# A change to a kernel

A Trainium2 kernel in raw Bass. Each change is traced through the code before it is run; then its result is given, and at the end why.

## The inputs

From the reference program:

~~~python
D_MODEL = 1024
BATCH = 1
SEQ = 512
DEPTH = 2
MIX_WIDTH = D_MODEL
MLA_WIDTH = D_MODEL // 2
SGU_WIDTH = D_MODEL // 4
POOL_WIDTH = D_MODEL // 4
MLA_HEADS = 4
V_HEAD = MLA_WIDTH // MLA_HEADS
QK_NOPE = 64
QK_ROPE = 32
QK_HEAD = QK_NOPE + QK_ROPE
Q_LORA = D_MODEL // 4
KV_LORA = D_MODEL // 8
ROPE_THETA = 10000.0
Q_BLOCK = 128
SGU_HEADS = 4
SGU_HEAD_DIM = SGU_WIDTH // SGU_HEADS
CHUNK = 128
POOL_WINDOWS = (2, 4, 8, 16)
POOL_GROUPS = len(POOL_WINDOWS)
POOL_GROUP_DIM = POOL_WIDTH // POOL_GROUPS
IN_WIDTH = Q_LORA + KV_LORA + QK_ROPE + 2 * SGU_WIDTH + POOL_WIDTH
FFN_HIDDEN = -(-8 * D_MODEL // (3 * 256)) * 256
EPS = 1e-6
HG_HEADS = 4
HG_HEAD_DIM = 128
HG_DIM = HG_HEADS * HG_HEAD_DIM
GLA_HEADS = 4
GLA_DK = 64
GLA_DV = 128
GLA_KDIM = GLA_HEADS * GLA_DK
GLA_VDIM = GLA_HEADS * GLA_DV
GLA_RANK = 16
GLA_TAU = 16.0
LA_CHUNK = 64
NSA_HEADS = 8
NSA_KV_GROUPS = 2
NSA_REP = NSA_HEADS // NSA_KV_GROUPS
NSA_DH = 64
NSA_DIM = NSA_HEADS * NSA_DH
SLC_BLK = 64
def setup_inputs(seed=0):
    out = dict(first_inputs(seed))
    for name, value in second_inputs(seed + 1).items():
        if name != "x":
            out[name + "_2"] = value
    return out
def setup_inputs(seed=0):
    import zlib
    import numpy as np
    out = dict(_drawn_inputs(seed))
    spreads = {}
    factors = {'g_mix_norm': 3.57,
     'g_q_lat': 8.0,
     'g_kv_lat': 4.229,
     'g_q_head': 7.56,
     'g_k_head': 8.0,
     'g_sgu_v': 26.944,
     'b_spatial': 8.0,
     'g_out_mla': 6.026,
     'g_out_sgu': 8.0,
     'g_out_pool': 8.0,
     'g_ffn_norm': 6.457,
     'norm1_g_2': 4.216,
     'hg_lb_2': 8.0,
     'hg_norm_g_2': 44.994,
     'gla_b_2': 4.319,
     'gla_norm_g_2': 43.733,
     'cmp_pos_k_2': 157.688,
     'cmp_pos_v_2': 123.098,
     'cmp_w1_k_2': 10.016,
     'cmp_w2_k_2': 9.751,
     'norm2_g_2': 19.251,
     'final_norm_g_2': 25.788,
     'cmp_w1_v_2': 2.724}
    for name, (base, spread) in spreads.items():
        noise = np.random.default_rng([zlib.crc32(name.encode()), seed]).standard_normal(out[name].shape)
        drawn = base * np.exp(spread * noise) if base else spread * noise
        out[name] = __import__('jax').numpy.asarray(drawn.astype(out[name].dtype))
    for name, factor in factors.items():
        out[name] = (out[name] * factor).astype(out[name].dtype)
    return out
~~~

## The kernel

This version passes the check below. Parts that the changes do not touch are left out, as marked.

~~~python
import math
from contextlib import ExitStack
import numpy as np
import concourse.bass as bass
from concourse import mybir
F32 = mybir.dt.float32
F32R = mybir.dt.float32r
I32 = mybir.dt.int32
U32 = mybir.dt.uint32
ACT = mybir.ActivationFunctionType
ALU = mybir.AluOpType
AX_X = mybir.AxisListType.X
P = 128
T = 512
NT = T // P
D = 1024
ND = D // P
LAYERS = 2
EPS = 1e-6
NEG = -1e30
TILE = 1024
RING = 3
# ... lines 23 to 25 left out
FFN_TILES = 3 * FB
PER1 = MIX1_TILES + FFN_TILES
PER2 = MIX2_TILES + FFN_TILES
BASE2 = LAYERS * PER1
# ... lines 30 to 33 left out
def columns(spec):
    out, at = {}, 0
# ... lines 36 to 39 left out
CONST, NCONST = columns([
# ... lines 41 to 45 left out
PAR1, NPAR1 = columns([
# ... lines 47 to 51 left out
NPAR = max(NPAR1, NPAR2)
class Signal:
    def __init__(self, sem, per, start=0):
        self.sem, self.per, self.start = sem, per, start
    def __call__(self, n, k):
        return self.sem, n * self.per + (self.start + k)
def build(nc, xT, pos, wstream, params, const, outT):
    ctx = ExitStack()
    with ctx:
        def sb(name, shape, dt=F32):
            return ctx.enter_context(nc.sbuf_tensor(name, shape, dt))
        def signal(name, per, start=0):
            return Signal(ctx.enter_context(nc.semaphore(name)), per, start)
        def later(first, per):
            return Signal(first.sem, per, first.start + LAYERS * first.per)
        x = sb("x", [P, ND, T])
        ring = sb("ring", [P, RING, TILE])
        cst = sb("cst", [P, NCONST])
        par = sb("par", [P, NPAR])
# ... lines 71 to 73 left out
        lbt = sb("lbt", [P, 40])
# ... lines 75 to 90 left out
        bank = [ctx.enter_context(nc.psum_tensor(f"bank{i}", [P, T], F32)) for i in range(8)]
# ... lines 92 to 101 left out
        def C(name, rows=slice(0, P)):
            return cst[rows, CONST[name]]
# ... lines 104 to 117 left out
        m1 = {name: view(at, *dims) for name, at, dims in [
# ... lines 119 to 126 left out
        mix = h
        m2 = {}
        at = 0
# ... lines 130 to 150 left out
        ksl = rope2
# ... lines 152 to 158 left out
        early = [(act_hi[:, 8 + 4 * s:10 + 4 * s, :].rearrange("p a t -> p (a t)"),
# ... lines 160 to 168 left out
        usq = view(13312, ND, T)
        def weights1(s):
            return early[s] if s < 2 else (w_hi[:, s % 2, :], w_lo[:, s % 2, :])
# ... lines 172 to 180 left out
        BEFORE = 29
        BY_SCALAR = BEFORE
        EARLY = 6
        OWN = ZS + EARLY - BY_SCALAR
        MERGE = [("gate", n) for n in range(EARLY, 12)] + [("branch", n) for n in range(6)] + \
# ... lines 186 to 188 left out
        NMERGE = len(MERGE)
        GATE_TILE = (39, 42, 45, 46, 47, 48)
        HIDDEN_TILE = (40, 41, 43, 44)
        slot = [ctx.enter_context(nc.semaphore(f"weights_in_slot{r}")) for r in range(RING)]
        s_const = ctx.enter_context(nc.semaphore("constants_loaded"))
        s_x0 = [ctx.enter_context(nc.semaphore(f"x_loaded{i}")) for i in range(ND // 2)]
        s_pos = ctx.enter_context(nc.semaphore("positions_and_columns_loaded"))
        s_one = ctx.enter_context(nc.semaphore("one_laid"))
        s_par = signal("params_loaded", 16)
# ... lines 198 to 200 left out
        x_ready = signal("residual_block_ready", ND)
        n_sq = signal("norm_squares", ND)
# ... lines 203 to 210 left out
        u_ready = signal("mixer_input_block_ready", ND)
# ... lines 212 to 218 left out
        gate_s = signal("gate_scaled", FB, 3)
        act_v = signal("ffn_hidden_value", FB)
        act_w = signal("ffn_hidden_scaled", FB)
        act_h = signal("ffn_hidden_high", FB)
        h_h = signal("ffn_input_high", ND)
# ... lines 224 to 231 stand in the diff
        w2_split = later(w1_split, BY_SCALAR + NMERGE + ND)
        hn = signal("h_normed", ND)
        hh_t = signal("h_high_made", ND)
        hh_l = signal("h_low_ready", ND)
        wo_h = signal("w_out_input_high", ND)
        wo_r = signal("w_out_input_ready", ND)
        z_mm = signal("projection_product", 19)
        z_out = signal("projection_copied", 19)
        z_sq = signal("z1_squares", 4)
# ... lines 241 to 308 left out
        lb_s = ctx.enter_context(nc.semaphore("lower_bounds"))
        lb_e = ctx.enter_context(nc.semaphore("lower_bound_exps"))
# ... lines 311 to 381 left out
        def halves(a, m, which):
            return a.rearrange("p (g two m) -> p g two m", two=2, m=m)[:, :, which, :]
# ... lines 384 to 437 left out
        FREE2 = [(w2_split, k + 1) for k in range(BY_SCALAR)] + [(w2_l, 2 * k + 2) for k in range(ZS - BY_SCALAR)]
        for t in range(39, 49):
            FREE2.append((ch_mm, HIDDEN_TILE.index(t) + 1) if t in HIDDEN_TILE else
                         (w2_l, 2 * (ZS - BY_SCALAR + GATE_TILE.index(t)) + 2))
        FREE2 += [(w2_split, BY_SCALAR + i + 1) for i in range(NMERGE + ND)]
        assert len(FREE1) == MIX1_TILES and len(FREE2) == MIX2_TILES, (len(FREE1), len(FREE2))
        @block.sync
        def _(sp):
            def load(t, r):
                sp.dma_start(ring[:, r, :],
                             wstream[bass.ds(t, 1)].rearrange("a p n -> p (a n)")).then_inc(slot[r], 16)
            def params_in(n):
                sp.dma_start(par[:, :], params[bass.ds(n, 1)].rearrange("a p n -> p (a n)")).then_inc(s_par.sem, 16)
            def layer(l, nf, base, per, free):
                mix = len(free)
                def wait_product(t):
                    if t < 0:
                        sp.wait_ge(*w_split(nf, t + 1))
                    elif t < mix:
                        if free[t] == "pad":
                            sp.wait_ge(*tile_in(l, base, per, t))
                        else:
                            sem, k = free[t]
# ... lines 461 to 467 stand in the diff
                params_in(nf + 1)
                with sp.Fori(1, 11) as it:
# ... lines 470 to 485 stand in the diff
                    .then_inc(s_out, 16)
            sp.wait_ge(s_out, 16 * (ND // 2))
        @block.tensor
        def _(pe):
            def product(out, lhsT, rhs, start=True, stop=True):
                return pe.matmul(out, lhsT, rhs, start=start, stop=stop)
            ALL = slice(0, P)
            def token_sums(b, parts):
                for m in range(NT):
                    for i, (a, rows) in enumerate(parts):
                        last = product(b[:, m:m + 1], a[rows, m * P:m * P + P], C("ones", rows)[:, 0:1],
                                       i == 0, i == len(parts) - 1)
                return last
            def spread(b, r, rows=P):
                for m in range(NT):
                    last = product(b[0:rows, m * P:m * P + P], r[:, m:m + 1].broadcast_to([P, rows]), C("ident"))
                return last
            def norm_sum(n, parts):
                token_sums(bank[6], [(usq[:, j, :], ALL) for j in parts]).then_inc(n_ss.sem, 1)
# ... lines 505 to 507 left out
            def spread_heads(b, r, first, n):
# ... lines 509 to 520 left out
            def token_tile(pair_, blocks, cols, outs, coming=None):
                for n, k in enumerate(blocks):
                    if coming is not None:
                        pe.wait_ge(*u_ready(coming, max(k + 1, NT)))
# ... lines 525 to 546 left out
            def ffn(nf, norm_pass, nsq):
                def gate_up(g, r, it):
                    for w, (banks, used) in enumerate(((bank[0:3], gate_s), (bank[3:6], act_ready))):
                        pe.wait_ge(w_split.sem, nf * FFN_TILES + it * 6 + (w_split.start + 2 * g + w + 1))
                        pe.wait_ge(used.sem, nf * FB + it * RING + (used.start + g - 2))
                        first = w == 0 and g == 0
                        if first:
                            pe.wait_ge(*x_ready(norm_pass, 6))
# ... lines 555 to 560 left out
                        if first:
                            pe.wait_ge(*n_ac(norm_pass, ND - 2))
                            pe.wait_ge(*n_sq(norm_pass, ND))
# ... lines 564 to 573 left out
                def down(d, it, first=False):
                    pe.wait_ge(w_split.sem, nf * FFN_TILES + it * 6 + (w_split.start + 2 * FB + d + 1))
# ... lines 576 to 587 left out
                down(0, 0, first=True)
                with pe.Fori(0, 3) as it:
# ... lines 590 to 597 left out
                pe.wait_ge(*w_split(nf, FFN_TILES - 1))
# ... lines 599 to 604 left out
                pe.wait_ge(*w_split(nf, FFN_TILES))
                for j in range(4, ND):
                    tail(FB - 2, j)
                    tail(FB - 1, j)
            def mixer1(l):
                def z_wait(g):
# ... lines 611 to 619 stand in the diff
                    last.then_inc(z_mm.sem, 1)
                def values(part):
                    pe.wait_ge(*w1_split(l, 5 + part))
                    if part == 0:
                        pe.wait_ge(*z_out(l, 3))
                    outs = [bank[1 + m // 2][:, (m % 2) * 256:(m % 2) * 256 + 256] for m in range(NT)]
                    token_tile(weights1(4 + part), range(4 * part, 4 * part + 4), 256, outs).then_inc(z_mm.sem, 1)
                def lat_sum(i):
                    blocks = ((0, 1), (2,))[i]
                    pe.wait_ge(*z_sq(l, blocks[-1] + 1))
                    token_sums(bank[3 + i], [(m1["sqlat"][:, c, :], ALL) for c in blocks]).then_inc(lat_ss.sem, 1)
# ... lines 631 to 633 left out
                def head_sum(i):
                    pe.wait_ge(*hd_sq(l, (3, 5)[i]))
                    parts = ((0, 0), (1, 1), (2, 2)) if i == 0 else ((3, 0), (4, 1))
                    for m in range(NT):
                        for n, (c, ind) in enumerate(parts):
                            last = product(bank[6][:, 4 * m:4 * m + 4], m1["hsq"][:, c, m * P:m * P + P],
                                           C("ind")[:, 4 * ind:4 * ind + 4], n == 0, n == len(parts) - 1)
                    last.then_inc(hd_ss.sem, 1)
                def rotate(i):
                    pe.wait_ge(*hd_n(l, 3 * i + 3))
                    product(bank[(5, 3)[i]][:, :], C("rot1"), (qx, kx)[i][:, 2, :]).then_inc(hd_rot.sem, 1)
# ... lines 645 to 650 stand in the diff
                lat_sum(0)
                dense(3, 3)
                norm_spread(2 * l)
                lat_sum(1)
                pe.wait_ge(*z_sq(l, 4))
                token_sums(bank[5], [(m1["sqkr"], slice(0, 32))]).then_inc(kr_ss.sem, 1)
# ... lines 657 to 660 left out
                pe.wait_ge(*tile_in(l, 0, PER1, 6))
                pe.wait_ge(*lat_n(l, 2))
                for i in range(3):
                    z_wait(6 + i)
                    for c in range(2):
                        at = c * 384 + i * P
                        last = product(bank[(6 + i) % 3][:, :], ring[:, 6 % RING, at:at + P], m1["qlat"][:, c, :],
                                       c == 0, c == 1)
                    last.then_inc(z_mm.sem, 1)
                pe.wait_ge(*tile_in(l, 0, PER1, 7))
# ... lines 671 to 675 left out
                def value(m):
                    g = (11, 12, 14, 15)[m]
                    z_wait(g)
                    product(bank[g % 3][:, :], m1["kvlat"][:, m * P:m * P + P],
                            ring[:, 7 % RING, 256:768]).then_inc(z_mm.sem, 1)
# ... lines 681 to 702 left out
                def score_pair(w):
                    for t in range(NT):
                        step = NT * w + t
                        if step >= 2:
                            pe.wait_ge(*at_m(l, step - 1))
# ... lines 708 to 801 left out
            def mixer2(l):
# ... lines 803 to 1023 left out
                def pair_pv(w, blocks):
# ... lines 1025 to 1032 left out
                    at = 128 * win + 64 * (j // 2)
# ... lines 1034 to 1051 left out
                def merge_gate(i, n, blocks=range(ND)):
                    if 0 in blocks:
                        pe.wait_ge(*w2_split(l, BY_SCALAR + i + 1))
# ... lines 1055 to 1065 left out
                def merge_branches(i, n):
                    pe.wait_ge(*w2_split(l, BY_SCALAR + i + 1))
# ... lines 1068 to 1106 left out
                for i, (kind, n) in enumerate(MERGE):
                    if kind == "branch":
                        merge_branches(i, n)
                    elif i > 1:
                        merge_gate(i, n)
                pe.wait_ge(*mg_s(l, 24))
                w_out(l + LAYERS, l, lambda l, k: w2_split(l, BY_SCALAR + NMERGE + k), m_hi, m_lo, range(ND))
# ... lines 1114 to 1121 left out
                for st in range(NT):
                    last = product(pv_bank(head)[:, st * P:T], lin_value(head, st), ST[head % 2][:, st, st * P:T],
                                   st == 0, st == NT - 1)
                last.then_inc(ln_pv.sem, 1)
            def lin_sum(l, head):
# ... lines 1127 to 1140 stand in the diff
            norm_spread(8)
        @block.gpsimd
        def _(po):
            def times_one(out, a, n):
                return po.tensor_tensor(out, a, one.broadcast_to([P, n]), ALU.mult)
            def halves(raw, pair_, high, count, done):
                times_one(pair_[0], raw, TILE).then_inc(high.sem, 1)
                po.wait_ge(high.sem, count)
                po.tensor_tensor(pair_[1], raw, pair_[0].bitcast(F32), ALU.subtract).then_inc(done.sem, 1)
            def mixer1(l):
                for s in range(10 + ND):
                    t = s if s < 6 else s + 2
                    po.wait_ge(*tile_in(l, 0, PER1, t))
                    if s == 2:
                        po.wait_ge(*down_out(l, 0))
                    elif 4 <= s < 8:
                        po.wait_ge(*z_mm(l, s - 1))
                    elif s in (8, 9):
                        po.wait_ge(*z_mm(l, (14, 17)[s - 8]))
                    elif s in (10, 11):
# ... lines 1161 to 1167 stand in the diff
                    po.wait_ge(sem, v + it * (16 * 6 // RING))
                    if s == 2:
                        po.wait_ge(*down_out(l + LAYERS, 0))
                    elif 4 <= s < 17:
                        po.wait_ge(*y_mm(l, s - 1))
                    elif s >= 17:
                        po.wait_ge(y_mm.sem, l * y_mm.per + it * 6 + (y_mm.start + s + 1))
                    halves(ring[:, s % RING, :], weights2(s), w2_h, l * w2_h.per + it * 6 + (w2_h.start + s + 1), w2_split)
                def split_merge(i):
                    t = MERGE_TILE + i
                    po.wait_ge(*tile_in(l, BASE2, PER2, t))
                    if i < NMERGE + 2:
                        po.wait_ge(*merge_freed(l, i))
                    else:
                        po.wait_ge(*wo_mm(l + LAYERS, i - NMERGE - 1))
                    n = BY_SCALAR + i + 1
                    halves(ring[:, t % RING, :], (w_hi[:, i % 2, :], w_lo[:, i % 2, :]), w2_h,
                           l * w2_h.per + (w2_h.start + n), w2_split)
                for s in range(17):
                    split(s)
                with po.Fori(0, 2) as it:
# ... lines 1189 to 1192 left out
            def ffn(l, nf, base, mix, per):
                def split(s, it=0):
                    raw, w = ring[:, (mix + s) % RING, :], s % 2
                    sem, v = tile_in(l, base, per, mix + s)
                    po.wait_ge(sem, v + it * 32)
                    if s < 2:
                        po.wait_ge(*wo_mm(nf, ND - 1 + s))
                    elif s < 2 * FB + 2:
                        po.wait_ge(gu_mm.sem, nf * gu_mm.per + it * 6 + (s - 1))
                    else:
                        po.wait_ge(down_mm.sem, nf * down_mm.per + it * 6 + (s - 2 * FB - 1))
                    if s < FFN_TILES - 1:
                        halves(raw, (w_hi[:, w, :], w_lo[:, w, :]), w_h, nf * w_h.per + it * 6 + (s + 1), w_split)
                    else:
                        for n, done in enumerate((w_first, w_split)):
                            c = slice(n * TILE // 2, (n + 1) * TILE // 2)
                            times_one(w_hi[:, w, c], raw[:, c], TILE // 2).then_inc(w_h.sem, 1)
                            po.wait_ge(*w_h(nf, FFN_TILES + n))
                            po.tensor_tensor(w_lo[:, w, c], raw[:, c], w_hi[:, w, c].bitcast(F32), ALU.subtract)\
                                .then_inc(done.sem, 1)
                for s in range(2):
                    split(s)
                with po.Fori(0, 7) as it:
                    for s in range(2, 8):
                        split(s, it)
                for s in range(44, 46):
                    split(s)
                with po.Fori(0, 3) as it:
                    for s in range(46, 52):
                        split(s, it)
                for s in range(64, 66):
                    split(s)
            po.sem_inc(w_split.sem, w_split.start)
            po.memset(one[:, :], 1.0).then_inc(s_one, 1)
            po.wait_ge(s_one, 1)
            with po.Fori(0, LAYERS) as l:
                mixer1(l)
                ffn(l, l, 0, MIX1_TILES, PER1)
            with po.Fori(0, LAYERS) as l:
                mixer2(l)
                ffn(l, l + LAYERS, BASE2, MIX2_TILES, PER2)
        @block.scalar
        def _(sc):
            def eps(rows, name="eps"):
                return C(name, rows)
# ... lines 1238 to 1249 stand in the diff
                for j in range(ND):
                    sc.activation(usq[:, j, :], x[:, j, :], ACT.Square).then_inc(n_sq.sem, 1)
            def norm_std(n):
                sc.wait_ge(*n_ss(n, 1))
                std(std4, bank[6], 1.0 / D, n_sd)
            def ffn(n, nf, gains, nsq):
                for j in range(ND):
                    sc.wait_ge(*x_ready(n, j + 1))
                    sc.activation(h_hi[:, j, :], x[:, j, :], ACT.Copy, scale=gains[:, j:j + 1]).then_inc(h_h.sem, 1)
                    sc.activation(nsq[:, j, :], x[:, j, :], ACT.Square).then_inc(n_sq.sem, 1)
                sc.wait_ge(*n_ss(n, 1))
                std(std4, bank[7], 1.0 / D, n_sd)
                sc.wait_ge(*n_rs(n, 1))
                sc.activation(rstd[:, 0, :], bank[6][:, :], ACT.Copy).then_inc(n_rp.sem, 1)
                def gate(g, r, it):
                    sc.wait_ge(gate_s.sem, nf * FB + it * 3 + (gate_s.start + g + 1))
                    sc.activation(sil[:, r, :], sil[:, r, :], ACT.Silu).then_inc(silu.sem, 1)
                with sc.Fori(0, 7) as it:
                    for r in range(3):
                        gate(r, r, it)
                gate(FB - 1, 0, 0)
            def mixer1(l):
# ... lines 1272 to 1274 left out
                def copy_z(g, dst, square=None, rows=ALL, done=None):
                    sc.wait_ge(*z_mm(l, g + 1))
                    if square is not None:
                        sc.activation(square, bank[g % 3][rows, :], ACT.Square).then_inc(done.sem, 1)
# ... lines 1279 to 1328 left out
                def pair_out(w):
                    sc.wait_ge(*at_v(l, w + 1))
                    for e in range(2):
                        c = 2 * w + e
                        sc.activation(mixsq[:, c, :], bank[2 + e][:, :], ACT.Square).then_inc(mx_sq.sem, 1)
# ... lines 1334 to 1341 left out
                for b in range(2):
                    col = par[:, PAR1["pool_scale"]][:, b:b + 1]
                    sc.wait_ge(*pl_mm(l, b + 1))
                    sc.activation(mixsq[:, 6 + b, :], bank[6 + b][:, :], ACT.Square, scale=col).then_inc(pl_q.sem, 1)
                    sc.activation(mix[:, 6 + b, :], bank[6 + b][:, :], ACT.Copy, scale=col).then_inc(pl_o.sem, 1)
# ... lines 1347 to 1361 left out
            def mixer2(l):
# ... lines 1363 to 1489 left out
                def cmp_exp(p):
                    sc.wait_ge(*cs_d(l, p + 1))
                    sc.activation(cm[p % 2], cm[p % 2], ACT.Exp).then_inc(cs_e.sem, 1)
# ... lines 1493 to 1569 left out
                for n in range(EARLY + 1, 24):
                    gate_out(n)
                    if n == 17:
                        for j in range(4):
                            merged_high(j)
                    elif n == 20:
                        for j in (4, 5):
# ... lines 1577 to 1598 stand in the diff
            def mul(out, a, b):
                return ve.tensor_tensor(out, a, b, ALU.mult)
            def add(out, a, b):
                return ve.tensor_tensor(out, a, b, ALU.add)
            def inverse(done, out=rstd4, a=std4):
                ve.reciprocal(out, a).then_inc(done.sem, 1)
            def front(j):
                ve.wait_ge(*u_h(j[0], j[1] + 1))
                ve.tensor_tensor(u_lo[j[1]], bank[j[1]][:, :], u_hi[j[1]].bitcast(F32), ALU.subtract)\
                    .then_inc(u_ready.sem, 1)
            def squares_added(n, squares, total, j):
                ve.wait_ge(*n_sq(n, j + 1))
                if j > 1:
                    ve.wait_ge(*n_ac(n, j - 1))
                add(total[:, :] if j < ND - 2 else squares[:, 0, :], squares[:, 0, :] if j == 1 else total[:, :],
                    squares[:, j, :]).then_inc(n_ac.sem, 1)
            def w_out(n, nf, gains, nsq, joined=None):
                def low(j):
                    ve.wait_ge(*h_h(nf, j + 1))
                    ve.scalar_tensor_tensor(h_lo[:, j, :], x[:, j, :], gains[:, j:j + 1], h_hi[:, j, :].bitcast(F32),
                                            ALU.mult, ALU.subtract).then_inc(f_ready.sem, 1)
                    if 0 < j < ND - 1:
                        squares_added(n, nsq, bank[6], j)
                for j in range(ND):
                    if joined is not None:
                        joined(j)
                    else:
                        ve.wait_ge(*wo_mm(nf, j + 1))
                        add(x[:, j, :], x[:, j, :], out_bank(j)[:, :]).then_inc(x_ready.sem, 1)
# ... lines 1628 to 1634 stand in the diff
                    ve.wait_ge(*n_rp(nf, 1))
                    ve.wait_ge(gu_mm.sem, nf * gu_mm.per + it * 6 + (2 * g + 1))
                    ve.wait_ge(act_ready.sem, nf * FB + it * RING + (act_ready.start + g - 2))
                    mul(sil[:, r, :], bank[r][:, :], rstd[:, 0, :]).then_inc(gate_s.sem, 1)
                    ve.wait_ge(silu.sem, nf * FB + it * RING + (g + 1))
                    ve.wait_ge(gu_mm.sem, nf * gu_mm.per + it * 6 + (2 * g + 2))
                    if isinstance(it, int):
                        hi, lo = act_hi[:, g, :], act_lo[:, g, :]
                    else:
                        hi, lo = (a[:, bass.ds(it * 3 + g, 1), :].rearrange("p a t -> p (a t)")
                                  for a in (act_hi, act_lo))
                    mul(sil[:, r, :], sil[:, r, :], bank[3 + r][:, :]).then_inc(act_v.sem, 1)
                    ve.wait_ge(act_v.sem, nf * FB + it * 3 + (g + 1))
                    mul(sil[:, r, :], sil[:, r, :], bank[6][:, :]).then_inc(act_w.sem, 1)
                    ve.wait_ge(act_w.sem, nf * FB + it * 3 + (g + 1))
                    ve.tensor_scalar(hi, sil[:, r, :], 1.0, None, ALU.mult).then_inc(act_h.sem, 1)
                    ve.wait_ge(act_h.sem, nf * FB + it * 3 + (g + 1))
                    ve.tensor_tensor(lo, sil[:, r, :], hi.bitcast(F32), ALU.subtract).then_inc(act_ready.sem, 1)
                with ve.Fori(0, 7) as it:
                    for r in range(3):
                        hidden(r, r, it)
                hidden(FB - 1, 0, 0)
# ... lines 1657 to 1672 stand in the diff
                for hd in range(4):
                    w = par[:, PAR1["w_sp"]][:, hd * P:hd * P + P]
                    mul(w, w, C("causalT")).then_inc(sg_w.sem, 1)
                ve.wait_ge(*n_sd(2 * l, 1))
                ve.scalar_tensor_tensor(e4, std4, EPS, std4, ALU.mult, ALU.mult).then_inc(n_e.sem, 1)
# ... lines 1678 to 1681 left out
                def variance(out, ss, scale, done):
                    ve.scalar_tensor_tensor(out, ss, scale, e4, ALU.mult, ALU.add).then_inc(done.sem, 1)
# ... lines 1684 to 1704 left out
                def step(i):
                    steps[0] += 1
                    i.then_inc(pw.sem, 1)
                    ve.wait_ge(*pw(l, steps[0]))
# ... lines 1709 to 1735 left out
                def rope(i):
# ... lines 1737 to 1740 left out
                    mul(rope_t, bank[(5, 3)[i]][:, :], m1["sin"]).then_inc(hd_t.sem, 1)
                    mul(v, v, m1["cos"]).then_inc(hd_t.sem, 1)
                    ve.wait_ge(*hd_t(l, 2 * i + 2))
                    add(v, v, rope_t).then_inc(hd_r.sem, 1)
# ... lines 1745 to 1748 left out
                for m in range(NT):
                    ve.scalar_tensor_tensor(m1["v"][:, m, :], m1["v"][:, m, :], sg_rstd[:, m:m + 1],
                                            par[:, PAR1["g_sgu"]], ALU.mult, ALU.mult).then_inc(sg_v.sem, 1)
# ... lines 1752 to 1794 left out
                def low_part_of(n):
# ... lines 1796 to 1800 left out
                    else:
                        ve.scalar_tensor_tensor(mix_lo[c], bank[2 + c % 2][:, :], gain("g_out", c),
                                                mix_hi[c].bitcast(F32), ALU.mult, ALU.subtract).then_inc(wo_r.sem, 1)
# ... lines 1804 to 1814 left out
                for b in range(2):
# ... lines 1816 to 1822 left out
                    mul(v, v, m1["u"][:, b, :]).then_inc(sg_g.sem, 1)
# ... lines 1824 to 1837 left out
                def joined(j):
# ... lines 1839 to 1843 left out
                    if j < 2:
                        ve.wait_ge(*wo_a(l, j + 1))
                        add(x[:, j, :], x[:, j, :], rest_bank(j)[:, :]).then_inc(wo_b.sem, 1)
# ... lines 1847 to 1849 left out
                    else:
                        ve.wait_ge(*wo_a(l, j + 1))
                        add(x[:, j, :], x[:, j, :], heads()).then_inc(wo_b.sem, 1)
                        ve.wait_ge(*wo_mm(l, j + 1))
                        second = rest_bank(j)[:, :]
                    ve.wait_ge(*wo_b(l, j + 1))
# ... lines 1856 to 1863 stand in the diff
                ve.wait_ge(*n_rs(2 * l + 4, 1))
                for j in range(ND):
                    ve.scalar_tensor_tensor(low_part[:, j, :], x[:, j, :], par[:, PAR2["g_in"]][:, j:j + 1],
                                            bank[7][:, :], ALU.mult, ALU.mult).then_inc(hn.sem, 1)
                for j in range(ND):
                    ve.wait_ge(*hh_t(l, j + 1))
                    ve.tensor_tensor(h_lo[:, j, :], low_part[:, j, :], h_hi[:, j, :].bitcast(F32), ALU.subtract)\
                        .then_inc(hh_l.sem, 1)
                for n in range(2):
                    ve.tensor_copy(lbt[:, 32 + 4 * n:36 + 4 * n], lbt[:, bass.ds(l * 4 + (16 + 8 * n), 4)])\
                        .then_inc(lb_l.sem, 1)
                ve.wait_ge(*lb_l(l, 2))
                for i in range(4):
                    lb, om = lbt[:, 32 + i:33 + i], lbt[:, 36 + i:37 + i]
                    kk, f = m2["hk"][:, i, :], m2["hlf"][:, i, :]
                    ve.wait_ge(*y_out(l, Y["hf", i][0] + 1))
                    ve.tensor_scalar(kk, kk, om, None, ALU.mult).then_inc(hf_k.sem, 1)
                    ve.tensor_scalar(f, f, om, lb, ALU.mult, ALU.add).then_inc(hf_f.sem, 1)
                    ve.wait_ge(*hf_f(l, 2 * i + 1))
                    ve.tensor_scalar(f, f, 1e-19, None, ALU.max).then_inc(hf_f.sem, 1)
                for i in range(2):
# ... lines 1885 to 1889 left out
                    ve.tensor_scalar(f, f, 1 / 16, None, ALU.mult).then_inc(gl_f.sem, 1)
                def place(v, group0, heads):
                    for n, (hd, _, _) in enumerate(heads):
# ... lines 1893 to 1900 left out
                        at = CONST["ident"].start + v * P
# ... lines 1902 to 1920 left out
                def lin_out(hd):
# ... lines 1922 to 1925 left out
                    ve.scalar_tensor_tensor(y, pv_bank(hd)[:, :], g, y, ALU.mult, ALU.mult).then_inc(lo_y.sem, 1)
                def low(n, half):
                    s = ZS - 10 + n
                    t = stream_tile(s)
                    ve.wait_ge(*w2_a(l, 2 * (s - BY_SCALAR) + half + 1))
# ... lines 1931 to 1935 left out
                for u, q, k, lf, heads in LIN:
                    X = m2["X"]
                    ve.memset(X, 0.0).then_inc(ln_x0.sem, 1)
                    for v in range(1, 10):
# ... lines 1940 to 1949 left out
                        if v <= 8:
                            add(halves(X, m, 0), halves(X, m, 0), ends(lf, m, 1)).then_inc(ln_x.sem, 1)
# ... lines 1952 to 1954 left out
                        mul(compact(qo, m), halves(q, m, 1), compact(m2["Eq"][c9 % 2], m)).then_inc(ln_q.sem, 1)
                        if v <= 8:
                            ve.wait_ge(*ln_x(l, c8 + 1))
                            add(halves(lf, m, 1), halves(lf, m, 1), ends(lf, m, 0)).then_inc(ln_p.sem, 1)
                        if v >= 2:
                            mul(halves(ko, m, 0), halves(k, m, 0), compact(m2["Ek"][c8 % 2], m)).then_inc(ln_k.sem, 1)
# ... lines 1961 to 2035 left out
                ve.tensor_copy(mask[:, 3 * P:4 * P], C("negdiag")).then_inc(ns_z.sem, 1)
# ... lines 2037 to 2066 left out
                for w in range(9):
                    if w >= 1:
                        pair_scale(w - 1)
                    for step in steps_of(w):
                        ws, t = step // NT, step % NT
                        ve.wait_ge(*ns_s(l, step + 1))
# ... lines 2073 to 2091 left out
                def merged_low(j):
                    ve.wait_ge(*wo_h(l + LAYERS, j + 1))
                    ve.tensor_tensor(m_lo[j], m2["m"][:, j, :], m_hi[j].bitcast(F32), ALU.subtract)\
                        .then_inc(wo_r.sem, 1)
                for r in range(24):
# ... lines 2097 to 2103 left out
                    if b > 0:
# ... lines 2105 to 2107 left out
                        add(m, m, out).then_inc(br_a.sem, 1)
# ... lines 2109 to 2113 left out
                    elif r == 21:
                        merged_low(6)
                merged_low(7)
                w_out(2 * l + 5, l + LAYERS, par[:, PAR2["g_ffn"]], squares[2])
            ve.sem_inc(act_ready.sem, act_ready.start)
            ve.sem_inc(gate_s.sem, gate_s.start)
            ve.sem_inc(f_ready.sem, f_ready.start)
            ang, turns, pf = m1["sin"], m1["cos"], m1["tb"]
            ve.wait_ge(s_pos, 32)
            k = [0]
            def step(i):
# ... lines 2125 to 2161 stand in the diff
            lb_step(mul(lbt[:, 4:8], lbt[:, 4:8], lbt[:, 12:16]))
            lb_step(add(lbt[:, 8:12], lbt[:, 0:4], lbt[:, 4:8]))
# ... lines 2164 to 2180 stand in the diff
            ve.wait_ge(*s_par(4, 16))
            for j in range(ND):
                ve.scalar_tensor_tensor(h[:, j, :], x[:, j, :], par[:, PAR1["g_in"]][:, j:j + 1], bank[7][:, :],
                                        ALU.mult, ALU.mult).then_inc(o_ready.sem, 1)
def parts_of_two_pi():
    out, rest = [], 2 * math.pi
    for _ in range(4):
        e = math.floor(math.log2(rest))
        q = 2.0 ** (e - 7)
        out.append(math.floor(rest / q) * q)
        rest -= out[-1]
    return out
TWO_PI_PARTS = parts_of_two_pi()
def constants(hg_lb):
# ... lines 2195 to 2208 left out
    for m in range(P):
        at = m % 32
# ... lines 2211 to 2223 left out
    ang = t.astype(np.float32)[None] * inv.astype(np.float32)[:, None]
# ... lines 2225 to 2238 left out
    c[:, CONST["invfreq"]] = np.tile(f, 8)[:, None]
# ... lines 2240 to 2250 left out
def row_tiles(w):
    k, n = w.shape
    per = TILE // n
# ... lines 2254 to 2272 left out
def stream2(w_in, w1_k, w1_v, branches, w_out, gate, up, down):
    sizes = dict(hq=512, hf=512, hi=512, hog=512, gq=256, gk=256, gv=512, glr=16, gog=512, nq=512, nkc=128,
                 nvc=128, nks=128, nvs=128, nkw=128, nvw=128, ngate=24, mgate=3072)
    s, at = {}, 0
# ... lines 2277 to 2306 left out
def kernel(**inputs):
# ... lines 2308 to 2310 left out
    tiles, params = [], []
# ... lines 2312 to 2351 left out
~~~

## The check

Each version is built for the chip and then run in the instruction-level simulator with its race detector on. The run must end, and the outputs must be finite and agree with the reference within bounds. A version can fail by a data race, a semaphore race, a deadlock, NaN or inf, wrong values, a read of memory that it has not written, or a refusal by the build. The simulator fills memory that was never written with NaN and refuses most reads of bytes that still belong to an earlier tile.

## Change 1, to the kernel above

~~~diff
--- before.py
+++ after.py
@@ -224,8 +224,8 @@
         w_h = signal("weight_tile_high", FFN_TILES + 1)
         w_split = signal("weight_tile_split", FFN_TILES, RING)
         w_first = signal("last_tile_first_half_split", 1)
-        w1_h = signal("mixer_tile_high", 10 + ND)
-        w1_split = signal("mixer_tile_split", 10 + ND)
+        w1_h = signal("mixer_tile_high", 11 + ND, 1)
+        w1_split = signal("mixer_tile_split", 11 + ND, 1)
         w2_h = later(w1_h, BY_SCALAR + NMERGE + ND)
         w2_a = signal("filler_half_high", 2 * OWN)
         w2_l = signal("filler_half_split", 2 * OWN)
@@ -461,7 +461,7 @@
                             sp.wait_ge(*sem(l, k))
                     else:
                         sp.wait_ge(*w_split(nf, t - mix + 1))
-                for t in range(mix + 2 * RING):
+                for t in range(RING, mix + 2 * RING):
                     wait_product(t - RING)
                     load(l * per + (base + t), t % RING)
                 sp.wait_ge(*f_ready(nf, ND))
@@ -470,16 +470,29 @@
                     for r in range(6):
                         sp.wait_ge(w_split.sem, nf * FFN_TILES + it * 6 + (w_split.start + r - RING + 1))
                         load(l * per + it * 6 + (base + mix + r), r % RING)
+            def next_layer(nf, at):
+                for t in range(RING):
+                    sp.wait_ge(*w_split(nf, t - RING + 1))
+                    load(at + t, t)
+            def x_in(j):
+                sp.dma_start(x[:, j:j + 2, :].rearrange("p a t -> p (a t)"), xT[:, j * T:(j + 2) * T])\
+                    .then_inc(s_x0[j // 2], 16)
+            sp.dma_start(par[:, PAR1["g_in"]], params[0, :, PAR1["g_in"]]).then_inc(s_x0[0], 16)
             sp.dma_start(m1["ta"].bitcast(I32), pos).then_inc(s_pos, 16)
             sp.dma_start(cst[:, COLUMNS], const[:, COLUMNS]).then_inc(s_pos, 16)
-            params_in(0)
-            for j in range(0, ND, 2):
-                sp.dma_start(x[:, j:j + 2, :].rearrange("p a t -> p (a t)"), xT[:, j * T:(j + 2) * T])\
-                    .then_inc(s_x0[j // 2], 16)
+            x_in(0)
+            load(0, 0)
+            for j in range(2, ND, 2):
+                x_in(j)
+            load(1, 1)
+            load(2, 2)
             with sp.Fori(0, LAYERS) as l:
                 layer(l, l, 0, PER1, FREE1)
-            with sp.Fori(0, LAYERS) as l:
+                next_layer(l + 1, l * PER1 + PER1)
+            for l in range(LAYERS):
                 layer(l, l + LAYERS, BASE2, PER2, FREE2)
+                if l < LAYERS - 1:
+                    next_layer(l + LAYERS + 1, BASE2 + (l + 1) * PER2)
             for j in range(0, ND, 2):
                 sp.wait_ge(*o_ready(0, j + 2))
                 sp.dma_start(outT[:, j * T:(j + 2) * T], h[:, j:j + 2, :].rearrange("p a t -> p (a t)"))\
@@ -611,9 +624,11 @@
                     if g >= 3:
                         pe.wait_ge(*z_out(l, g - 2))
                 def dense(g, s):
-                    pe.wait_ge(*w1_split(l, s + 1))
+                    pe.wait_ge(*w1_split(l, s + 1 if g else 0))
                     z_wait(g)
                     for k in range(ND):
+                        if g == 0 and k == ND // 2:
+                            pe.wait_ge(*w1_split(l, 1))
                         if g == 0:
                             pe.wait_ge(*u_ready(l, k + 1))
                         last = block_product(bank[g % 3][:, :], weights1(s), k, u_hi[k], u_lo[k], k == 0, k == ND - 1)
@@ -645,6 +660,7 @@
                 dense(0, 0)
                 dense(1, 1)
                 dense(2, 2)
+                pe.wait_ge(s_const, 16)
                 pe.wait_ge(*n_ac(2 * l, ND - 2))
                 pe.wait_ge(*n_sq(2 * l, ND))
                 norm_sum(2 * l, (0, ND - 1))
@@ -1127,14 +1143,12 @@
                 pe.wait_ge(*lo_y(l, head + 1))
                 token_sums(pv_bank(head), [(sq[:, head % 2, :], ALL)]).then_inc(lo_ss.sem, 1)
             pe.sem_inc(down_out.sem, down_out.start)
-            pe.wait_ge(s_const, 16)
             with pe.Fori(0, LAYERS) as l:
                 mixer1(l)
                 ffn(l, 2 * l + 1, squares[1])
             with pe.Fori(0, LAYERS) as l:
                 mixer2(l)
                 ffn(l + LAYERS, 2 * l + 5, squares[2])
-            pe.wait_ge(*u_ready(2 * LAYERS, ND))
             pe.wait_ge(*n_ac(8, ND - 2))
             pe.wait_ge(*n_sq(8, ND))
             norm_sum(8, (0, ND - 1))
@@ -1161,7 +1175,15 @@
                         po.wait_ge(*z_mm(l, 18 + s - 10))
                     elif s >= 12:
                         po.wait_ge(*wo_mm(l, s - 11))
-                    halves(ring[:, t % RING, :], weights1(s), w1_h, l * w1_h.per + (s + 1), w1_split)
+                    if s == 0:
+                        for n in range(2):
+                            c = slice(n * TILE // 2, (n + 1) * TILE // 2)
+                            times_one(early[0][0][:, c], ring[:, 0, c], TILE // 2).then_inc(w1_h.sem, 1)
+                            po.wait_ge(*w1_h(l, n))
+                            po.tensor_tensor(early[0][1][:, c], ring[:, 0, c], early[0][0][:, c].bitcast(F32),
+                                             ALU.subtract).then_inc(w1_split.sem, 1)
+                    else:
+                        halves(ring[:, t % RING, :], weights1(s), w1_h, l * w1_h.per + (w1_h.start + s + 1), w1_split)
             def mixer2(l):
                 def split(s, it=0):
                     sem, v = tile_in(l, BASE2, PER2, s)
@@ -1238,12 +1260,17 @@
             def std(out, b, scale, done, eps_name="eps"):
                 sc.activation(out, b[:, 0:NT], ACT.Sqrt, bias=eps(ALL, eps_name), scale=scale).then_inc(done.sem, 1)
             ALL = slice(0, P)
-            def front(n, nf, tables=False):
-                sc.wait_ge(*s_par(nf, 16))
+            def front(n, nf, first=False):
+                if not first:
+                    sc.wait_ge(*s_par(nf, 16))
                 for j in range(ND):
                     g = par[:, PAR1["g_in"]][:, j:j + 1]
-                    sc.wait_ge(*x_ready(n, j + 1))
-                    if tables and j == 2:
+                    if not first:
+                        sc.wait_ge(*x_ready(n, j + 1))
+                    elif j % 2 == 0:
+                        sc.wait_ge(s_x0[j // 2], 16 if j else 32)
+                    if first and j == 4:
+                        sc.dma_start(par[:, ND:NPAR], params[0, :, ND:NPAR]).then_inc(s_par.sem, 16)
                         sc.dma_start(cst[:, TABLES], const[:, TABLES]).then_inc(s_const, 16)
                     sc.activation(bank[j][:, :], x[:, j, :], ACT.Copy, scale=g)
                     sc.activation(u_hi[j], x[:, j, :], ACT.Copy, scale=g).then_inc(u_h.sem, 1)
@@ -1577,22 +1604,25 @@
                             merged_high(j)
                 for j in (6, 7):
                     merged_high(j)
+            sc.wait_ge(lb_s, 3)
+            sc.activation(lbt[:, 0:8], lbt[:, 0:8], ACT.Exp).then_inc(lb_e, 1)
             front(0, 0, True)
-            sc.wait_ge(s_const, 16)
             sc.wait_ge(s_rope, 9)
             sc.activation(m1["cos"], m1["sin"], ACT.Sin, scale=0.5).then_inc(s_ropea, 1)
             sc.wait_ge(s_ropea, 1)
             sc.activation(m1["sin"], m1["sin"], ACT.Sin).then_inc(s_ropea, 1)
-            sc.wait_ge(lb_s, 3)
-            sc.activation(lbt[:, 0:8], lbt[:, 0:8], ACT.Exp).then_inc(lb_e, 1)
             with sc.Fori(0, LAYERS) as l:
                 mixer1(l)
                 ffn(2 * l + 1, l, par[:, PAR1["g_ffn"]], squares[1])
                 front(2 * l + 2, l + 1)
-            with sc.Fori(0, LAYERS) as l:
+            for l in range(LAYERS):
                 mixer2(l)
                 ffn(2 * l + 5, l + LAYERS, par[:, PAR2["g_ffn"]], squares[2])
-                front(2 * l + 6, l + LAYERS + 1)
+                if l < LAYERS - 1:
+                    front(2 * l + 6, l + LAYERS + 1)
+            for j in range(ND):
+                sc.wait_ge(*x_ready(8, j + 1))
+                sc.activation(usq[:, j, :], x[:, j, :], ACT.Square).then_inc(n_sq.sem, 1)
             norm_std(8)
         @block.vector
         def _(ve):
@@ -1628,7 +1658,7 @@
                     if j > 0:
                         low(j - 1)
                 low(ND - 1)
-            def ffn(n, nf):
+            def ffn(n, nf, last=False):
                 ve.wait_ge(*n_sd(n, 1))
                 inverse(n_rc)
                 def hidden(g, r, it):
@@ -1657,16 +1687,19 @@
                 for j in range(ND):
                     ve.wait_ge(*down_out(nf, j + 1))
                     add(x[:, j, :], x[:, j, :], bank[j][:, :]).then_inc(x_ready.sem, 1)
-                    if j > 0:
+                    if not last and j > 0:
                         front((nf + 1, j - 1))
-                front((nf + 1, ND - 1))
+                    elif last and j > 1:
+                        squares_added(n + 1, usq, bank[0], j - 1)
+                if not last:
+                    front((nf + 1, ND - 1))
+                    for j in range(1, ND - 1):
+                        squares_added(n + 1, usq, bank[5], j)
             def mixer1(l):
                 def gain(name, j, rows=slice(0, P)):
                     return par[rows, PAR1[name]][:, j:j + 1]
                 def normed(out, src, g, rs, sig):
                     ve.scalar_tensor_tensor(out, src, g, rs, ALU.mult, ALU.mult).then_inc(sig.sem, 1)
-                for j in range(1, ND - 1):
-                    squares_added(2 * l, usq, bank[5], j)
                 ve.memset(amask[:, 0:3 * P], 0.0).then_inc(at_z.sem, 1)
                 ve.tensor_copy(amask[:, 3 * P:4 * P], C("negdiag")).then_inc(at_z.sem, 1)
                 ve.wait_ge(*s_par(l, 16))
@@ -1856,8 +1889,6 @@
                     add(x[:, j, :], x[:, j, :], second).then_inc(x_ready.sem, 1)
                 w_out(2 * l + 1, l, par[:, PAR1["g_ffn"]], squares[1], joined)
             def mixer2(l):
-                for j in range(1, ND - 1):
-                    squares_added(2 * l + 4, usq, bank[5], j)
                 ve.wait_ge(*s_par(l + LAYERS, 16))
                 ve.wait_ge(*n_sd(2 * l + 4, 1))
                 inverse(n_rc)
@@ -2125,37 +2156,21 @@
                 k[0] += 1
                 i.then_inc(s_rope, 1)
                 ve.wait_ge(s_rope, k[0])
-            def x_landed(j):
-                ve.wait_ge(s_x0[j // 2], 16)
-                ve.sem_inc(x_ready.sem, 2)
-            step(ve.tensor_copy(pf, m1["ta"].bitcast(I32)))
-            step(ve.tensor_scalar(ang, pf, C("invfreq"), None, ALU.mult))
-            x_landed(0)
-            step(ve.tensor_scalar(turns, ang, 1 / (2 * math.pi), 12582912.0, ALU.mult, ALU.add))
-            step(ve.tensor_scalar(turns, turns, 12582912.0, None, ALU.subtract))
-            x_landed(2)
-            x_landed(4)
-            for part in TWO_PI_PARTS[:2]:
-                step(ve.scalar_tensor_tensor(ang, turns, -part, ang, ALU.mult, ALU.add))
-            x_landed(6)
-            for part in TWO_PI_PARTS[2:]:
-                step(ve.scalar_tensor_tensor(ang, turns, -part, ang, ALU.mult, ALU.add))
-            step(ve.tensor_scalar(ang, ang, 3.1415925, -3.1415925, ALU.min, ALU.max))
-            for j in range(ND):
-                front((0, j))
-            ve.memset(ksl[:, :, :], 0.0)
-            ve.wait_ge(s_const, 16)
             a, b = C("lb")[:, 0:4], C("lb")[:, 4:8]
             ve.tensor_tensor(lbt[:, 8:12], a, b, ALU.max).then_inc(lb_s, 1)
             ve.wait_ge(lb_s, 1)
             ve.tensor_tensor(lbt[:, 0:4], a, lbt[:, 8:12], ALU.subtract).then_inc(lb_s, 1)
             ve.tensor_tensor(lbt[:, 4:8], b, lbt[:, 8:12], ALU.subtract).then_inc(lb_s, 1)
-            ve.wait_ge(lb_e, 1)
             n = [3]
             def lb_step(i):
                 n[0] += 1
                 i.then_inc(lb_s, 1)
                 ve.wait_ge(lb_s, n[0])
+            step(ve.tensor_copy(pf, m1["ta"].bitcast(I32)))
+            step(ve.tensor_scalar(ang, pf, C("invfreq"), None, ALU.mult))
+            step(ve.tensor_scalar(turns, ang, 1 / (2 * math.pi), 12582912.0, ALU.mult, ALU.add))
+            step(ve.tensor_scalar(turns, turns, 12582912.0, None, ALU.subtract))
+            ve.wait_ge(lb_e, 1)
             lb_step(add(lbt[:, 8:12], lbt[:, 0:4], lbt[:, 4:8]))
             lb_step(ve.reciprocal(lbt[:, 12:16], lbt[:, 8:12]))
             lb_step(mul(lbt[:, 0:4], lbt[:, 0:4], lbt[:, 12:16]))
@@ -2164,17 +2179,26 @@
             lb_step(ve.tensor_tensor(lbt[:, 16:20], lbt[:, 0:4], lbt[:, 0:4], ALU.subtract))
             lb_step(ve.tensor_tensor(lbt[:, 20:24], lbt[:, 8:12], lbt[:, 0:4], ALU.subtract))
             lb_step(ve.tensor_scalar(lbt[:, 24:32], lbt[:, 16:24], -1.0, 1.0, ALU.mult, ALU.add))
+            for part in TWO_PI_PARTS[:2]:
+                step(ve.scalar_tensor_tensor(ang, turns, -part, ang, ALU.mult, ALU.add))
+            for j in range(ND):
+                front((0, j))
+            ve.sem_inc(x_ready.sem, ND)
+            for part in TWO_PI_PARTS[2:]:
+                step(ve.scalar_tensor_tensor(ang, turns, -part, ang, ALU.mult, ALU.add))
+            step(ve.tensor_scalar(ang, ang, 3.1415925, -3.1415925, ALU.min, ALU.max))
+            for j in range(1, ND - 1):
+                squares_added(0, usq, bank[5], j)
+            ve.memset(ksl[:, :, :], 0.0)
             ve.wait_ge(s_ropea, 2)
             step(mul(turns, turns, turns))
             step(ve.tensor_scalar(turns, turns, -2.0, 1.0, ALU.mult, ALU.add))
             with ve.Fori(0, LAYERS) as l:
                 mixer1(l)
                 ffn(2 * l + 1, l)
-            with ve.Fori(0, LAYERS) as l:
+            for l in range(LAYERS):
                 mixer2(l)
-                ffn(2 * l + 5, l + LAYERS)
-            for j in range(1, ND - 1):
-                squares_added(8, usq, bank[5], j)
+                ffn(2 * l + 5, l + LAYERS, l == LAYERS - 1)
             ve.wait_ge(*n_sd(8, 1))
             inverse(n_rc)
             ve.wait_ge(*n_rs(8, 1))
~~~

### Trace

1. The hunks, in order.
- `w1_h`, `w1_split`: per 18 becomes 19, start 1.
- Sync `layer`: the load loop starts at `RING`. A new `next_layer` loads slots 0 to 2. The prologue loads `g_in` on `s_x0[0]`, positions and `COLUMNS` on `s_pos`, x, and tiles 0 to 2. `params_in(0)` is removed.
- Tensor `dense`: g = 0 waits for `w1_split` twice. `pe.wait_ge(s_const, 16)` moves behind `dense(2, 2)`. The final `u_ready` wait is removed.
- GpSimd `mixer1`: tile 0 is split in two halves.
- Scalar `front(first)`: waits on `s_x0`, and loads `par[:, ND:NPAR]` and `TABLES` at j = 4.
- Scalar prologue: the `lb_s` wait and the Exp move ahead of `front`. `sc.wait_ge(s_const, 16)` is removed. The last `front` becomes squares only.
- Vector `ffn(last)`: `squares_added` moves in from the mixers, into `bank[0]` on the last layer.
- Vector prologue: the `lb` block moves to the top. `x_landed` and `ve.wait_ge(s_const, 16)` are removed. `x_ready` gets one increment of 8.

2. Do the `w1` counts agree? `w1_split(l, k)` = 19l + 1 + k.
- Layer 0, s = 0: half 0 brings the count to 1 = `w1_split(0, 0)`, the first wait of `dense(0, 0)`. Half 1 brings it to 2 = `w1_split(0, 1)`, waited at k = 4.
- s = 1 gives 3 = `w1_split(0, 2)`. s = 17 gives 19.
- Layer 1: half 0 gives 20 = `w1_split(1, 0)`.
- `w1_h(l, n)` = 19l + 1 + n matches the two `times_one` increments, and `l*19 + 1 + s + 1` matches later tiles.
- `later` gives start 1 + 38 = 39, but GpSimd has made only 38 increments after two layers. `w2_h` then waits for `39 + s + 1` = 40 at s = 0, with one `times_one` to come: 39. That is one short unless another increment arrives.
- The only `sem_inc` in the printed GpSimd prologue is `po.sem_inc(w_split.sem, w_split.start)`.
- If an unseen line did increment `w1_split` by `start`, every count above would be one higher: `w1_split(0, 0)` = 1 would be met before any split.
- Before the change the start was 0, so no such increment had a purpose, and the diff adds none.

3. Follow that count to `mixer2`. Is the first `halves` wait reachable? `split(0)` calls `halves(..., w2_h, l * w2_h.per + it * 6 + (w2_h.start + s + 1), w2_split)`. With l = 0, it = 0, s = 0 the wait is `w2_h.start + 1`.
- Before: start = 0 + 2·18 = 36, wait 37, count after `times_one` 37.
- After: start = 1 + 2·19 = 39, wait 40. The count is 2 × (2 + 17) = 38, then 39 after `times_one`.
- The printed incrementers of that semaphore are GpSimd's own `times_one` calls, and GpSimd stands blocked at `po.wait_ge(high.sem, count)`.
- The line `w2_h = later(w1_h, ...)` is unchanged in the diff. Nothing reaches 40. `w2_split` never rises, so Tensor's projections in `mixer2` wait for ever. This hang is certain if the run gets that far.

4. Does anything fail earlier? Start with the moved `lb` reads. Vector now runs `ve.tensor_tensor(lbt[:, 8:12], a, b, ALU.max)` on `C("lb")` right after `ve.wait_ge(s_pos, 32)`. The passing code ran it right after `ve.wait_ge(s_const, 16)`.
- `s_pos` covers `cst[:, COLUMNS]`; `s_const` covers `cst[:, TABLES]`.
- If `lb` lies in `TABLES`, its DMA is issued by Scalar inside `front` at j = 4. That comes after `sc.wait_ge(lb_s, 3)`, which comes after these reads, so the reads would precede the write on every schedule.
- The column list (lines 41 to 45) and the definitions of `COLUMNS` and `TABLES` are left out, so this cannot be decided from the printed lines.

5. The removed `s_const` waits: who else reads the tables?
- Vector `mixer1` has `ve.tensor_copy(amask[:, 3 * P:4 * P], C("negdiag"))` before its `s_par` wait. The removed `ve.wait_ge(s_const, 16)` ordered it after the `TABLES` load.
- What now precedes it on Vector: `s_pos`, `lb_s`, `s_rope`, `lb_e`, `u_h`, `n_sq`, `n_ac`, `s_ropea`. The Scalar signals among these follow the `dma_start` in issue order only, since Scalar's own `s_const` wait is gone too.
- The Trainium skill, "DMA: Bandwidth & Descriptors", states that only the full semaphore count says the data has landed. No printed wait on `s_const` lies on any chain into this copy. Tensor's wait comes after `dense(2, 2)`, and Vector waits on no Tensor signal before the copy.
- `negdiag` is a 128-column matrix, used beside `0:3 * P` of the mask. Whether it belongs to `TABLES` is in the omitted lines; a slice named `COLUMNS` holding `invfreq` is the less likely home.
- `mul(w, w, C("causalT"))` follows `ve.wait_ge(*s_par(l, 16))`. That DMA is issued before the `TABLES` one, so its completion does not cover the tables either.
- Both reads are DMA-write against Vector-read pairs with no printed ordering, in layer 0, long before step 3's hang.

6. Scalar's first `front`. `s_x0[0]` reaches 32 only when `g_in` and x blocks 0, 1 have both landed. j = 2, 4, 6 wait 16 on their own semaphores. `par[:, ND:NPAR]` is disjoint from an 8-column `g_in` if that is first in `PAR1` (list left out). `s_par` still gets 16. Vector's reads of x are reached through `u_h` and later chains. `std` reads `eps` after `n_ss`, which follows Tensor's `s_const` wait, and after Scalar's `lb_s` wait, which follows Vector's `s_pos` wait, so that read is ordered whichever of the two loads brings `eps`.

7. `x_ready`: `sem_inc(..., ND)` gives 8 before `mixer1`; the next waits are `x_ready(1, j + 1)` = 9 upward. The totals agree with the four removed increments of 2.

8. Ring. Prologue tiles 0 to 2 fill fresh slots. `next_layer(l + 1, ...)` waits `w_split(nf, -2..0)`, the same values as the removed t = 0..2 trips. For l = 1 it loads `2·PER1` = `BASE2`, correct. GpSimd half n writes columns 0:512 and 512:1024, matching k < 4 and k ≥ 4 if a block is 128 columns.

9. Last layer. `squares_added(8, usq, bank[0], j - 1)` for j = 2..7 covers 1..6. `bank[0]` was read by the j = 0 add; `n_sq(8, 2)` follows `x_ready(8, 2)`, so the write is ordered. Tensor's `norm_sum(8)` writes `bank[6]`; `n_sq(8, ND)` follows `x_ready(8, 8)`, after Vector's reads of all banks, which replaces the removed `u_ready` wait.

10. Recheck of step 2's start value. `w1_h(0, 0)` = 1 and `w1_split(0, 0)` = 1 are met without a pre-increment, so mixer 1 is consistent. `later` carries the extra 1 into `w2`: mixer 1's last count is `w1_split(1, 18)` = 19 + 1 + 18 = 38, which confirms 38 against a start of 39. The omitted lines 1189 to 1192 continue the split loops and come after the blocked wait.

11. Weighing. Two faults stand out. The unordered reads of `negdiag` and `causalT` come first in time, but they depend on where the omitted definition puts those names. The off-by-one in `later` follows from printed lines alone and holds on every schedule. If the two matrices are in `TABLES`, as their size suggests, the race detector should stop the run in layer 0, before GpSimd reaches `mixer2`; nothing printed orders those reads, whatever the timing. The hang is the fallback. The expected first failure is the unordered access to the constant tables.

Verdict before the run: it fails with a data race (chance of passing: 3 in 100).

### Result

The version failed with a data race.

~~~text
RaceCondition: Single-core race (core 0)
READ(cst) without proper synchronization with prior op WRITE(cst) that updates constants_loaded to 16, but this READ only waited on constants_loaded >= 0. The prior op is SDMA packets on HWDGE queue of Activation (qActDynamicHW) engines 0,1,2,3,4,5,6,7,8,9,10,11,12,13,14,15 (#1 on engine 0).
Prior Instruction I-9231 : ACT DMACopy out=[dt.float32@cst_set:[[2873, 128], [1, 2824]]] in=[dt.float32@const_set:[[2873, 128], [1, 2824]]] queue=qActDynamicHW mode=Copy oob_is_err=True cce_op=AluOpType.bypass single_packet=False ant_dge_precooked=True  update:S[constants_loaded]+=16
Current Instruction I-11755 : DVE TensorCopy out=[dt.float32@arena_set+30080:[[34304, 128], [1, 128]]] in=[dt.float32@cst_set+1152:[[2873, 128], [1, 128]]]  update:S[attention_mask_laid]++1
~~~

## Trying a fix

Step 5 found it: DVE's `C("negdiag")` read at `cst_set+1152`, I-11755, waits only on `constants_loaded >= 0`, while the ACT DMA I-9231 raises it to 16. Vector regains its `s_const` wait before `mixer1`. Step 3's `w2_h` and `w2_split` starts become 38, the increments made.

~~~diff
--- before.py
+++ after.py
@@ -227,8 +227,8 @@
         w1_h = signal("mixer_tile_high", 11 + ND, 1)
         w1_split = signal("mixer_tile_split", 11 + ND, 1)
-        w2_h = later(w1_h, BY_SCALAR + NMERGE + ND)
+        w2_h = Signal(w1_h.sem, BY_SCALAR + NMERGE + ND, LAYERS * w1_h.per)
         w2_a = signal("filler_half_high", 2 * OWN)
         w2_l = signal("filler_half_split", 2 * OWN)
-        w2_split = later(w1_split, BY_SCALAR + NMERGE + ND)
+        w2_split = Signal(w1_split.sem, BY_SCALAR + NMERGE + ND, LAYERS * w1_split.per)
         hn = signal("h_normed", ND)
         hh_t = signal("h_high_made", ND)
@@ -2191,4 +2191,5 @@
                 squares_added(0, usq, bank[5], j)
             ve.memset(ksl[:, :, :], 0.0)
+            ve.wait_ge(s_const, 16)
             ve.wait_ge(s_ropea, 2)
             step(mul(turns, turns, turns))
~~~

The full count of 16 now precedes every Vector table read in `mixer1`, `causalT` included, and Scalar issues that DMA without needing a later Vector signal, so no cycle arises. The first `mixer2` wait becomes 39, which the first `times_one` reaches. The remaining risk is a hidden fault: Scalar no longer waits on `s_par` in layer 0 and is covered only through other engines, and left-out lines may read parameters earlier. Chance of passing: 77 in 100.

The patched version passed the check.

The run confirms that the version passes with the three edits together; the patched version was not run on a chip. The patch cures both faults, but no run tested the wait or the two start values alone. The wait stands earlier than the rule asks: the last two `turns` steps read no table, so it could stand just before the `negdiag` copy. Naming that copy as I-11755 rests on the left-out layout.

## Why change 1 failed

The rule comes from the Trainium skill, "DMA: Bandwidth & Descriptors": only the full 16 on the completion semaphore means that the data has landed. Before the change, Vector's prologue wait on `s_const` protected the copy. A chip could take stale bytes into the attention mask whenever the load is late (not run).

A signal made by `later` must start at the number of increments really made on its semaphore. An offset that no increment backs must not be carried over; the hang that it would cause was not run.

The trace in hindsight. Step 5 decided it. Two clauses are too wide, and neither changes a conclusion. Step 5 says that the Scalar signals follow the `dma_start`, but `lb_e` and the first four `u_h` increments come from instructions issued before it. Step 9 puts `x_ready(8, 8)` after Vector's reads of all banks, but `squares_added(8, usq, bank[0], 6)` reads `bank[0]` after it; the read of `bank[6]` is covered as stated. Steps 5 and 11 rested on a guess from size that `negdiag` lies in `TABLES`; the message's ranges settle it if its read is that copy. Step 4's doubt closes too: the patched version keeps the early `lb` reads behind `s_pos` and passes, so `lb` likely lies in `COLUMNS`. The count of steps 2, 3 and 10 recounts correctly. Steps 6 and 8 leaned on left-out layouts (`PAR1`, block width), unchanged in the patched version.

To carry over. When a prologue is reordered and a wait on a load's semaphore is dropped from an engine, list every reader of that buffer on that engine, and on the engines ordered after the load only through its signals, and find what orders each after the load, such as a chain through the full count of the loads on that semaphore (here 16); a compute signal from the engine that issued the DMA does not count by itself, but does if a wait for the full count, its own or one that reaches it through another engine's signal, comes before it. When a signal gains a start offset, recount every signal derived from it.
